# A change to a kernel

A Trainium2 kernel in raw Bass. Each change is traced through the code before it is run; then its result is given, and at the end why.

## The inputs

From the reference program:

~~~python
D_MODEL = 1024
BATCH = 1
SEQ = 512
DEPTH = 1
CTX_LEN = 256
GRID_W = 64
N_MOD = 6
ADA_SCALE = 0.5
LN_EPS = 1e-5
DN_ALPHA = (2 * DEPTH) ** 0.25
DN_BETA = (8 * DEPTH) ** -0.25
SSD_HEADS = 8
SSD_HEAD_DIM = 64
SSD_INNER = SSD_HEADS * SSD_HEAD_DIM
SSD_GROUPS = 2
SSD_STATE = 128
SSD_CONV = 3
SSD_CHUNK = 128
SSD_XBC = SSD_INNER + 2 * SSD_GROUPS * SSD_STATE
RWKV_HEADS = 4
RWKV_HEAD_DIM = 64
RWKV_WIDTH = RWKV_HEADS * RWKV_HEAD_DIM
RWKV_DECAY_LORA = 64
RWKV_ICLR_LORA = 64
RWKV_GATE_LORA = 128
RWKV_COLS = 3 * RWKV_WIDTH + 2 * RWKV_DECAY_LORA + 2 * RWKV_ICLR_LORA + RWKV_GATE_LORA
RWKV_LNX_EPS = 64e-5
GLA_HEADS = 4
GLA_KEY_DIM = 32
GLA_VAL_DIM = 64
GLA_K_WIDTH = GLA_HEADS * GLA_KEY_DIM
GLA_V_WIDTH = GLA_HEADS * GLA_VAL_DIM
GLA_GATE_LORA = 16
GLA_GATE_NORMALIZER = 16.0
GLA_CHUNK = 16
MIX_WIDTH = SSD_INNER + RWKV_WIDTH + GLA_V_WIDTH
N_EXPERTS = 64
TOP_K = 8
N_GROUPS = 8
TOPK_GROUPS = 4
EXPERT_DIM = 256
SHARED_DIM = 256
ROUTED_SCALE = 2.5
def setup_inputs(seed=0):
    out = dict(first_inputs(seed))
    for name, value in second_inputs(seed + 1).items():
        if name != "x":
            out[name + "_2"] = value
    return out
def setup_inputs(seed=0):
    import zlib
    import numpy as np
    out = dict(_drawn_inputs(seed))
    spreads = {}
    factors = {'ssd_conv_b': 3.512,
     'ssd_d': 3.195,
     'rwkv_w2': 3.695,
     'rwkv_a0': 6.4,
     'rwkv_kk': 2.67,
     'rwkv_lnx_w': 3.084,
     'rwkv_lnx_b': 4.662,
     'gla_norm_w': 2.88,
     'g_subln_2': 3.53,
     'g_ffn_2': 2.874,
     'g_final_2': 2.796}
    for name, (base, spread) in spreads.items():
        noise = np.random.default_rng([zlib.crc32(name.encode()), seed]).standard_normal(out[name].shape)
        drawn = base * np.exp(spread * noise) if base else spread * noise
        out[name] = jnp.asarray(drawn.astype(out[name].dtype))
    for name, factor in factors.items():
        out[name] = (out[name] * factor).astype(out[name].dtype)
    return out
~~~

## The kernel

This version passes the check below. Parts that the changes do not touch are left out, as marked.

~~~python
import numpy as np
import concourse.bass as bass
from concourse import mybir
from contextlib import ExitStack
F32 = mybir.dt.float32
I32 = mybir.dt.int32
ALU = mybir.AluOpType
ACT = mybir.ActivationFunctionType
AX = mybir.AxisListType
D = 1024
NIN = 3504
E05 = float(np.exp(-0.5))
ALPHA = float(2 ** 0.25)
def _const_mats():
    i = np.arange(128)
    s, t = i[:, None], i[None, :]
    m = {}
    for d in range(2):
        le = (s <= t) if d == 0 else (s >= t)
        lt = (s < t) if d == 0 else (s > t)
        gt = (s > t) if d == 0 else (s < t)
        b64 = s // 64 == t // 64
# ... lines 23 to 41 left out
    m["bd"] = s // 32 == np.arange(256)[None, :] // 64
    m["sw64"] = (s // 64 == t // 64) & ((s % 64 + 32) % 64 == t % 64)
    m["sw32"] = (s // 32 == t // 32) & ((s % 32 + 16) % 32 == t % 32)
    r0 = np.zeros((128, 128))
    r0[0] = 1
    m["row0"] = r0
    out, at, parts = {}, 0, []
# ... lines 49 to 54 left out
def _rope_tables():
    out = []
    for dim in (64, 32):
        half = dim // 2
        inv = 10000.0 ** (-np.arange(0, dim, 2, dtype=np.float32) / np.float32(dim))
        ang = np.arange(512, dtype=np.float32)[:, None] * inv.astype(np.float32)[None, :]
        c, s = np.cos(ang).T, np.sin(ang).T
        p = np.arange(128) % dim
        out.append(c[p % half])
        out.append(np.where((p < half)[:, None], -s[p % half], s[p % half]))
    return np.ascontiguousarray(np.stack(out, 1).astype(np.float32))
COLS = [("conv_w", 24), ("conv_b", 8), ("mu", 36), ("a0", 4), ("kk", 2), ("ka", 2), ("rk", 2),
        ("lnw", 2), ("lnb", 2), ("c", 8), ("cc", 8), ("g_mix", 16), ("g_ffn", 16), ("g_sub", 2),
        ("gla_w", 2), ("ssd_w", 4)]
ROWS = [("dtb", 16), ("alog", 16), ("ssd_d", 8), ("w0", 512), ("gb", 256), ("ln1w", 1024), ("ln1b", 1024),
        ("ln2w", 1024), ("ln2b", 1024), ("rb", 64), ("gfin", 1024), ("lam", 512)]
def _offsets(items):
    o, at = {}, 0
    for n, w in items:
        o[n] = (at, w)
        at += w
    return o, at
CO, CN = _offsets(COLS)
RO, RN = _offsets(ROWS)
class Queues:
    def __init__(self, nc, ctx):
        self.nc, self.ctx = nc, ctx
        self.q = {e: [] for e in ("pe", "act", "dve", "pool", "sp")}
        self.sem = {e: ctx.enter_context(nc.semaphore("s_" + e)) for e in ("pe", "act", "dve", "pool")}
        self.n = {e: 0 for e in self.sem}
        self.seen = {e: {} for e in self.q}
        self.dsem = [ctx.enter_context(nc.semaphore(f"s_dma{i}")) for i in range(48)]
        self.dn = [0] * 48
        self.dnext = 0
    def wait(self, e, *toks):
        for t in toks:
            if t is None:
                continue
            if isinstance(t, list):
                self.wait(e, *t)
                continue
            name, s, v = t
            if self.seen[e].get(name, 0) >= v:
                continue
            self.seen[e][name] = v
            self.q[e].append(lambda eng, s=s, v=v: eng.wait_ge(s, v))
    def op(self, e, fn, *toks, chain=None):
        self.wait(e, *toks)
        if (e != "pe" if chain is None else chain) and self.n[e]:
            self.wait(e, (e, self.sem[e], self.n[e]))
        self.n[e] += 1
        s = self.sem[e]
        self.q[e].append(lambda eng: fn(eng).then_inc(s, 1))
        return (e, s, self.n[e])
    def last(self, e):
        return (e, self.sem[e], self.n[e]) if self.n[e] else None
    def all(self):
        return [self.last(e) for e in self.sem]
    def dma(self, e, fn, *toks):
        i = self.dnext
        self.dnext = (i + 1) % 48
        s = self.dsem[i]
        if self.dn[i]:
            self.wait(e, (f"d{i}", s, self.dn[i]))
        self.wait(e, *toks)
        self.dn[i] += 16
        self.q[e].append(lambda eng: fn(eng).then_inc(s, 16))
        return (f"d{i}", s, self.dn[i])
    def barrier(self, engines=("pe", "act", "dve", "pool")):
        toks = self.all()
        for e in engines:
            self.wait(e, *toks)
    def emit(self):
        block = self.ctx.enter_context(self.nc.Block())
        for e, deco in (("sp", block.sync), ("act", block.scalar), ("dve", block.vector),
                        ("pool", block.gpsimd), ("pe", block.tensor)):
            lst = self.q[e]
            def body(eng, lst=lst):
                for f in lst:
                    f(eng)
            deco(body)
def run(*gens):
    gens = list(gens)
    while gens:
        for g in list(gens):
            try:
                next(g)
            except StopIteration:
                gens.remove(g)
class Ring:
    def __init__(self, K, buf, size):
        self.K, self.buf, self.size, self.pos, self.live = K, buf, size, 0, []
    def take(self, n):
        if self.pos + n > self.size:
            self.pos = 0
        a, b = self.pos, self.pos + n
        self.pos = b
        over = [x for x in self.live if x[0] < b and a < x[1]]
        self.live = [x for x in self.live if not (x[0] < b and a < x[1])]
        ent = [a, b, None]
        self.live.append(ent)
        for x in over:
            assert x[2] is not None, "ring slot still in use"
        return ent, self.buf[:, a:b], [x[2] for x in over]
    def load(self, srcs, n):
        ent, ap, over = self.take(n)
        toks = []
        for o, w, a, src in srcs:
            dst = ap[:, o:o + w]
            if a:
                dst = dst.rearrange("p (a b) -> p a b", a=a)
            toks.append(self.K.dma("sp", lambda e, dst=dst, src=src: e.dma_start(dst, src), over))
        return ent, ap, toks
def build(nc, A, out, DBG=None):
    ctx = ExitStack()
    with ctx:
        _program(nc, ctx, A, out, DBG)
def _program(nc, ctx, A, out, DBG):
    K = Queues(nc, ctx)
    op = K.op
    cmap, _ = _const_mats()
    def sb(name, shape, dt=F32, c=ctx):
        return c.enter_context(nc.sbuf_tensor(name, shape, dt))
    banks = [ctx.enter_context(nc.psum_tensor(f"ps{i}", [128, 512], F32)) for i in range(8)]
    free = [(b, None) for b in banks]
    def bank():
        b, tok = free.pop(0)
        K.wait("pe", tok)
        return b
    def give(b, *toks):
        free.append((b, list(toks)))
    def mm(o, l, r, *toks, start=True, stop=True, after=False):
        return op("pe", lambda e: e.matmul(o, l, r, start=start, stop=stop), *toks, chain=after)
    def tr(o, i, idn, *toks):
        return op("pe", lambda e: e.transpose(o, i, idn), *toks)
    def tt(o, a, b, alu, *toks, e="dve"):
        return op(e, lambda g: g.tensor_tensor(o, a, b, alu), *toks)
    def ts(o, a, s1, s2, o1, o2, *toks, e="dve"):
        if s2 is None:
            return op(e, lambda g: g.tensor_scalar(o, a, s1, None, o1), *toks)
        return op(e, lambda g: g.tensor_scalar(o, a, s1, s2, o1, o2), *toks)
    def stt(o, a, s, b, o1, o2, *toks):
        return op("dve", lambda g: g.scalar_tensor_tensor(out=o, in0=a, scalar=s, in1=b, op0=o1, op1=o2), *toks)
    def act(o, i, f, *toks, bias=None, scale=1.0, accum=None):
        kw = {"scale": scale}
        if bias is not None:
            kw["bias"] = bias
        if accum is not None:
            kw["accum_out"] = accum
        return op("act", lambda g: g.activation(o, i, f, **kw), *toks)
    def copy(o, i, *toks, e="dve"):
        if e == "act":
            return act(o, i, ACT.Copy, *toks)
        return op(e, lambda g: g.tensor_copy(o, i), *toks)
    def memset(o, v, *toks, e="pool"):
        return op(e, lambda g: g.memset(o, v), *toks)
    def recip(o, i, *toks):
        return op("dve", lambda g: g.reciprocal(o, i), *toks)
    def max8(o, i, *toks):
        return op("dve", lambda g: g.max(o, i), *toks)
    def strike(o, m, i, *toks):
        return op("dve", lambda g: g.match_replace(out=o, in_to_replace=m, in_values=i, imm_value=-3e38), *toks)
    def red(o, i, alu, *toks):
        return op("dve", lambda g: g.tensor_reduce(o, i, AX.X, alu), *toks)
    def dump(name, ap, *toks):
        if DBG is None or name not in DBG:
            return
        K.wait("sp", K.all())
        t = K.dma("sp", lambda e: e.dma_start(DBG[name], ap))
        for e in ("pe", "act", "dve", "pool"):
            K.wait(e, t)
    def bc(ap, n):
        return ap.unsqueeze(2).to_broadcast([ap.shape[0], ap.shape[1], n])
    def bcm(ap, n):
        return ap.unsqueeze(1).to_broadcast([ap.shape[0], n, ap.shape[1]])
    csb = sb("csb", [128, A["cst"].shape[1]])
    col = sb("col", [128, CN])
    xt = sb("xt", [128, 4, D])
    RS = 12288
    ringbuf = sb("ring", [128, RS])
    ring = Ring(K, ringbuf, RS)
# ... lines 236 to 238 left out
    def C(name):
        a, w = cmap[name]
        return csb[:, a:a + w]
    def cc(name, j=0, n=1):
        a = CO[name][0] + j
        return col[:, a:a + n]
    ident = C("ident")
    def rowload(dst, name, *toks, e="sp", j=0, n=None):
        a, w = RO[name]
        n = n or w
        src = A["rows"][:, a + j:a + j + n].partition_broadcast(128) if False else A["rows"][0:1, a + j:a + j + n].to_broadcast([128, n])
        return K.dma(e, lambda g: g.dma_start(dst, src), *toks)
    for e in ("pe", "dve", "act", "pool"):
        K.wait(e, t_cst, t_col)
    eps5 = sb("eps5", [128, 4])
    t_eps = memset(eps5[:, 0:1], 1e-5)
    memset(eps5[:, 1:2], 64e-5)
    memset(eps5[:, 2:3], 1e-6)
    t_eps = memset(eps5[:, 3:4], 1.0)
    K.wait("act", t_eps)
    EPS5, EPS64, EPS6, ONE = (eps5[:, j:j + 1] for j in range(4))
    stt6 = sb("stt6", [128, 2, 6])
    mv = sb("mv", [128, 2])
    rstd = sb("rstd", [128, 2])
    def ln_stats(src, *toks):
        for j in range(2):
            op("dve", lambda g, j=j: g.bn_stats(stt6[:, j, :], src[:, j * 512:(j + 1) * 512]), *toks)
        t = op("dve", lambda g: g.bn_aggr(mv[:, :], stt6[:, :, :]))
        t = act(rstd[:, 1:2], mv[:, 1:2], ACT.Sqrt, t, bias=EPS5)
        return recip(rstd[:, 0:1], rstd[:, 1:2], t)
    uT = sb("uT", [128, 8, 768])
    ym = uT[:, :, :].rearrange("p k t -> p (k t)")[:, 0:4096].rearrange("p (k t) -> p k t", k=8)
    modc = sb("modc", [128, 4, 8, 2])
    scv = sb("scv", [128, 8, 2])
    sig = sb("sigc", [128, 16])
    act(sig[:, 0:16], cc("c", 0, 16), ACT.Sigmoid)
    t = tt(sig[:, 0:16], sig[:, 0:16], cc("c", 0, 16), ALU.mult, K.last("act"))
    t_sc = copy(scv[:, :, :], sig[:, 0:16].rearrange("p (b k) -> p k b", b=2))
    def ada(sec, mrow, brow, g12=None):
        tb = K.dma("sp", lambda e: e.dma_start(brow[0:1, :], A["ada_b"][0:1, sec * D:(sec + 1) * D]), K.last("pe"))
        for h in range(2):
            w = sec * D + h * 512
            ent, wap, tk = ring.load([(0, 4096, 8, A["ada_w"][:, w:w + 512].rearrange("(k p) n -> p k n", p=128))], 4096)
            wv = wap.rearrange("p (k n) -> p k n", k=8)
            b = bank()
            mm(b[0:2, :], C("ones")[0:1, 0:2], brow[0:1, h * 512:(h + 1) * 512], tb, tk, t_sc, start=True, stop=False)
            for k in range(8):
                t = mm(b[0:2, :], scv[:, k, :], wv[:, k, :], start=False, stop=(k == 7))
            ent[2] = t
            t = act(mrow[0:2, h * 512:(h + 1) * 512], b[0:2, :], ACT.Copy, t, K.last("pe"))
            give(b, t)
            yield
        slot = {0: 0, 1: 1, 3: 2, 4: 3}.get(sec)
        if slot is not None:
            b = bank()
            for k in range(8):
                t = tr(b[:, 2 * k:2 * k + 2], mrow[0:2, k * 128:(k + 1) * 128], ident[0:2, 0:2], t)
            yield
            t = ts(modc[:, slot, :, :].rearrange("p k b -> p (k b)"), b[:, 0:16], 1.0 if slot in (1, 3) else 0.0, None, ALU.add, None, t)
            give(b, t)
        else:
            for h in range(2):
                b = bank()
                t = mm(b[:, :], C("row0")[0:2, :], mrow[0:2, h * 512:(h + 1) * 512], t)
                t2 = act(g12[:, 0 if sec == 2 else 1, h * 512:(h + 1) * 512], b[:, :], ACT.Copy, t)
                give(b, t2)
        yield
    with ExitStack() as s0:
# ... lines 307 to 324 left out
    xn = sb("xn", [128, 2, D], c=uctx)
    t_ctx = K.dma("sp", lambda e: e.dma_start(ctxt[:, :, :], A["ctx"].rearrange("(b p) d -> p b d", p=128)), K.all())
    t_mod = K.last("dve")
    xnt = [None, None]
    for b6 in range(6):
        src = ctxt[:, b6, :] if b6 < 2 else xt[:, b6 - 2, :]
        ln_stats(src, t_x, t_ctx)
        ts(xn[:, b6 % 2, :], src, mv[:, 0:1], rstd[:, 0:1], ALU.subtract, ALU.mult, xnt[b6 % 2])
        tn = K.last("dve")
        s = 1 if b6 < 2 else 0
        for hf in range(2):
# ... lines 336 to 354 left out
    def wload(c0, n):
        ent, wap, tk = ring.load([(0, 8 * n, 8, A["w_in"][:, c0:c0 + n].rearrange("(k p) n -> p k n", p=128))], 8 * n)
        return ent, wap.rearrange("p (k n) -> p k n", k=8), tk
    def proj_tok(wv, lo, n, b6, tk):
        b = bank()
        for k in range(8):
            t = mm(b[:, 0:n], uT[:, k, b6 * 128:(b6 + 1) * 128], wv[:, k, lo:lo + n], t_u, tk, start=(k == 0), stop=(k == 7))
        return b, t
    def proj_ch(wv, lo, n, tk, ctxtoo=True):
        b = bank()
        for k in range(8):
            t = mm(b[0:n, :], wv[:, k, lo:lo + n], uT[:, k, 256:768], t_u, tk, start=(k == 0), stop=(k == 7))
        b2 = None
        if ctxtoo:
            b2 = bank()
            for k in range(8):
                t = mm(b2[0:n, 0:256], wv[:, k, lo:lo + n], uT[:, k, 0:256], start=(k == 0), stop=(k == 7))
        return b, b2, t
    ent, wv, tk = wload(1536, 16)
# ... lines 374 to 377 left out
    ent[2] = K.last("pe")
# ... lines 379 to 381 left out
    act(sp1, sp1, ACT.Exp, scale=-1.0)
    t = act(sp1, sp1, ACT.Ln, bias=ONE)
    t_dt = stt(dtf, dtf, 0.0, sp1, ALU.max, ALU.add, t)
    ent, wv, tk = wload(0, 512)
# ... lines 386 to 389 left out
    ent[2] = K.last("pe")
    ent, wv, tk = wload(3248, 256)
# ... lines 392 to 395 left out
    ent[2] = K.last("pe")
    ent, wv, tk = wload(2832, 384)
# ... lines 398 to 401 left out
    b, b2, t = proj_ch(wv, 0, 128, tk)
    t1 = copy(gkT[:, 256:768], b[:, :], t, e="act")
    t2 = copy(gkT[:, 0:256], b2[:, 0:256], t, e="act")
    give(b, t1)
    give(b2, t2)
    ent[2] = K.last("pe")
    ent, wv, tk = wload(2704, 128)
    b, _, t = proj_ch(wv, 0, 128, tk, False)
    t1 = act(gqT[:, :], b[:, :], ACT.Copy, t, scale=32 ** -0.5)
    give(b, t1)
    ent[2] = t
    ent, wv, tk = wload(3216, 32)
    b, b2, t = proj_ch(wv, 0, 32, tk)
    t1 = copy(gdT[:, 256:768], b[0:32, :], t, e="act")
    t2 = copy(gdT[:, 0:256], b2[0:32, 0:256], t, e="act")
    give(b, t1)
    give(b2, t2)
    ent[2] = t
# ... lines 420 to 428 left out
        ent, wv, tk = wload(c0, w)
# ... lines 430 to 461 left out
        ent[2] = K.last("pe")
# ... lines 463 to 467 left out
    FW = [0, 1, 2, 3, 4, 5]
    BW = [1, 0, 5, 4, 3, 2]
    ORD = (FW, BW)
# ... lines 471 to 476 left out
    big, scr, over = ring.take(8704)
# ... lines 478 to 502 left out
        t1 = act(xst[:, u, :], b[:, :], ACT.Copy, t, K.last("dve"))
# ... lines 504 to 507 left out
        t2 = act(btk[:, u, :], b[:, 0:256], ACT.Copy, t)
# ... lines 509 to 572 left out
    seen = set()
# ... lines 574 to 604 left out
    big, scr, over = ring.take(8704)
# ... lines 606 to 618 left out
    t1 = K.dma("sp", lambda e: e.dma_start(gux[:, :], A["gux"]), K.all())
    t2 = K.dma("sp", lambda e: e.dma_start(gbr[:, :], A["rows"][0:1, RO["gb"][0]:RO["gb"][0] + 256]), K.all())
# ... lines 621 to 631 left out
    act(gf, gf, ACT.Exp, scale=-1.0)
# ... lines 633 to 635 left out
    def gla_unit(d, b6, first, s_in):
# ... lines 637 to 643 left out
        t3 = ts(cq[:, :], b[:, 0:128], 640.0, -640.0, ALU.min, ALU.max, t, K.last("act"))
        pe0 = K.last("pe")
        t2 = act(eq[:, 3, :], b[:, 384:512], ACT.Exp, t, pe0, K.last("dve"), scale=1.0 / 16)
# ... lines 647 to 657 left out
        S = Sg[:, d, :, :]
# ... lines 659 to 701 left out
    seen = set()
# ... lines 703 to 753 left out
        for lo, n_ in ((0, 512), (512, 256)):
# ... lines 755 to 761 left out
        for lo, n_ in ((0, 512), (512, 256)):
# ... lines 763 to 780 left out
    big, scr, over = ring.take(8192)
# ... lines 782 to 785 left out
    OPC = scr[:, 4096:5120].rearrange("p (a q t) -> p a q t", a=4, q=2)
    OPT = scr[:, 5120:6144].rearrange("p (a c) -> p a c", a=4)
    BV = sb("BV", [128, 256], c=s4)
    U0 = sb("U0", [128, 256], c=s4)
    TK = sb("TK", [128, 2, 128], c=s4)
    SA = sb("SA", [128, 256], c=s4)
    Hr = sb("Hr", [128, 2, 2, 64], c=s4)
    memset(Hr[:, :, :, :], 0.0, e="dve")
    def v4(x):
        return x.rearrange("p (h t) -> p h t", h=4)
    def hp(h):
        return slice(64 * (h % 2), 64 * (h % 2) + 64), h // 2
    def rw_unit(d, b6, first):
# ... lines 799 to 832 left out
        t_t = t
        def prod(i, j, msk, dst):
            b = bank()
            for h in (0, 2, 1, 3):
                ps_, q = hp(h)
                t = mm(b[:, h * 128:(h + 1) * 128], OPC[ps_, i, q, :], OPC[ps_, j, q, :], t_c, after=h == 1)
            t = tt(dst[:, :, :], v4(b[:, :]), bcm(C(msk), 4), ALU.mult, t)
            give(b, t)
            return t
# ... lines 842 to 915 left out
    seen = set()
# ... lines 917 to 925 left out
    t5 = tmp[:, 0:512]
    t6 = tmp2[:, 0:512]
    X = slice(256, 768)
# ... lines 929 to 956 left out
    K.barrier()
    s3.close()
    m1.close()
    g12 = sb("g12", [128, 2, D])
    with ExitStack() as s0:
        mrow = sb("mrow2", [2, D], c=s0)
        brow = sb("brow2", [1, D], c=s0)
        for s in (2, 3, 4, 5):
            run(ada(s, mrow, brow, g12))
        K.barrier()
    m2 = ExitStack()
    hT = sb("hT", [128, 8, 512], c=m2)
    fac = sb("fac", [128, 4, D], c=m2)
    wtok = sb("wtok", [128, 4, 64], c=m2)
    m3 = ExitStack()
    lnr = sb("lnr", [128, 4, D], c=m3)
    xn = sb("xn2", [128, 2, D], c=m3)
    rwt = sb("rwt", [128, 8, 64], c=m3)
    rb = sb("rb", [128, 64], c=m3)
    sel = sb("sel", [128, 64], c=m3)
    sco = sb("sco", [128, 64], c=m3)
    m8 = sb("m8", [128, 8, 8], c=m3)
    gs = sb("gs", [128, 32], c=m3)
    K.wait("sp", K.all())
    tl = [rowload(lnr[:, 0, :], "ln1w"), rowload(lnr[:, 1, :], "ln1b"),
          K.dma("sp", lambda e: e.dma_start(rwt[:, :, :], A["router_w"].rearrange("(k p) n -> p k n", p=128))),
          rowload(rb[:, :], "rb")]
    def out_proj(W, i, src, dst_fn):
        pass
    ents = []
    for hf in range(2):
        ent, wap, tk = ring.load([(0, 4096, 8, A["w_out"][:, hf * 512:(hf + 1) * 512].rearrange("(k p) n -> p k n", p=128))], 4096)
        wv = wap.rearrange("p (k n) -> p k n", k=8)
# ... lines 990 to 998 left out
        ent[2] = K.last("pe")
    def layer_norm(x, w, bb, *toks):
        ln_stats(x, *toks)
        ts(x, x, mv[:, 0:1], rstd[:, 0:1], ALU.subtract, ALU.mult)
        tt(x, x, w, ALU.mult, *toks)
        return tt(x, x, bb, ALU.add)
    xnt = [None, None]
    for i in range(4):
        layer_norm(xt[:, i, :], lnr[:, 0, :], lnr[:, 1, :], *tl)
        ln_stats(xt[:, i, :])
        tn = ts(xn[:, i % 2, :], xt[:, i, :], mv[:, 0:1], rstd[:, 0:1], ALU.subtract, ALU.mult, xnt[i % 2])
        for hf in range(2):
            b = bank()
            for k in range(4):
                t = tr(b[:, k * 128:(k + 1) * 128], xn[:, i % 2, (hf * 4 + k) * 128:(hf * 4 + k + 1) * 128], ident, tn)
            xnt[i % 2] = t
            for k in range(4):
                kk = hf * 4 + k
                t2 = act(hT[:, kk, i * 128:(i + 1) * 128], b[:, k * 128:(k + 1) * 128], ACT.Identity, t,
                         bias=modc[:, 2, kk, 0:1], scale=modc[:, 3, kk, 0:1])
            give(b, t2)
    t_h = K.last("act")
    dump("x1", xt[:, :, :])
    dump("hT", hT[:, :, :])
    for i in range(4):
# ... lines 1024 to 1037 left out
        tt(s3_, s3_, bc(gs[:, 24:32], 8), ALU.add)
        max8(gs[:, 8:16], sel[:, :])
        strike(sel[:, :], gs[:, 8:16], sel[:, :])
        ts(sel[:, :], sel[:, :], -2e38, None, ALU.is_lt, None)
        tt(sel[:, :], sel[:, :], sco[:, :], ALU.mult)
        red(gs[:, 0:1], sel[:, :], ALU.add)
        recip(gs[:, 1:2], gs[:, 0:1])
        ts(wtok[:, i, :], sel[:, :], gs[:, 1:2], 2.5, ALU.mult, ALU.mult)
    dump("wtok", wtok[:, :, :])
    K.barrier()
    m3.close()
    m4 = ExitStack()
    hid = sb("hid", [128, 2, 2, 512], c=m4)
    gsl = sb("gsl", [128, 2, 512], c=m4)
    hrel = [None, None]
    gi = 0
    for e in range(65):
        src = A["ew"][e] if e < 64 else A["sw"]
        ent, wap, tk = ring.load([(0, 6144, 0, src)], 6144)
        w1 = wap[:, 0:2048].rearrange("p (k n) -> p k n", k=8)
        w3 = wap[:, 2048:4096].rearrange("p (k n) -> p k n", k=8)
        w2 = wap[:, 4096:6144].rearrange("p (k n) -> p k n", k=2)
        H = hid[:, e % 2, :, :]
        for f in range(2):
            b = bank()
            for k in range(8):
                t = mm(b[:, :], w1[:, k, f * 128:(f + 1) * 128], hT[:, k, :], tk, t_h, start=(k == 0), stop=(k == 7))
            b2 = bank()
            for k in range(8):
                t2 = mm(b2[:, :], w3[:, k, f * 128:(f + 1) * 128], hT[:, k, :], start=(k == 0), stop=(k == 7))
            g = gsl[:, gi % 2, :]
            t = act(g, b[:, :], ACT.Silu, t, hrel[gi % 2])
            give(b, t)
            t = tt(H[:, f, :], g, b2[:, :], ALU.mult, t, t2)
            hrel[gi % 2] = t
            give(b2, t)
            gi += 1
        t_h2 = t
        for i in range(4):
            for n_ in range(2):
                b = bank()
                for f in range(2):
                    t = mm(b[:, :], H[:, f, i * 128:(i + 1) * 128], w2[:, f, n_ * 512:(n_ + 1) * 512], t_h2, start=(f == 0), stop=(f == 1))
                o = fac[:, i, n_ * 512:(n_ + 1) * 512]
                if e == 0:
                    t = ts(o, b[:, :], wtok[:, i, 0:1], None, ALU.mult, None, t)
                elif e < 64:
                    t = stt(o, b[:, :], wtok[:, i, e:e + 1], o, ALU.mult, ALU.add, t)
                else:
                    t = tt(o, b[:, :], o, ALU.add, t)
                give(b, t)
        ent[2] = K.last("pe")
    dump("fac", fac[:, :, :])
    K.barrier()
    m4.close()
# ... lines 1093 to 1102 left out
    m2.close()
    m6 = ExitStack()
    hT = sb("hT2", [128, 8, 512], c=m6)
    xn = sb("xn3", [128, D], c=m6)
    rope = sb("rope", [128, 4, 512], c=m6)
    t_rope = K.dma("sp", lambda e: e.dma_start(rope[:, :, :], A["rope"]), K.all())
    lamr = sb("lamr", [128, 512], c=m6)
    lms = sb("lms", [128, 8], c=m6)
# ... lines 1111 to 1122 left out
        tt(lms[:, 6 + l:7 + l], lms[:, 5:6], lms[:, 4:5], ALU.subtract, K.last("act"))
        ts(lms[:, 6 + l:7 + l], lms[:, 6 + l:7 + l], -li, None, ALU.add, None)
    def rms_rows(x, *toks):
        act(xn[:, :], x, ACT.Square, K.last("dve"), K.last("pe"), *toks, accum=mv[:, 0:1])
        act(rstd[:, 1:2], mv[:, 0:1], ACT.Sqrt, bias=EPS6, scale=1.0 / D)
        return recip(rstd[:, 0:1], rstd[:, 1:2], K.last("act"))
    def rms_T(gname, l):
        for i in range(4):
            rms_rows(xt[:, i, :])
            tn = ts(xn[:, :], xt[:, i, :], rstd[:, 0:1], None, ALU.mult, None, K.last("pe"))
            for hf in range(2):
                b = bank()
                for k in range(4):
                    t = tr(b[:, k * 128:(k + 1) * 128], xn[:, (hf * 4 + k) * 128:(hf * 4 + k + 1) * 128], ident, tn)
                for k in range(4):
                    kk = hf * 4 + k
                    t2 = act(hT[:, kk, i * 128:(i + 1) * 128], b[:, k * 128:(k + 1) * 128], ACT.Copy, t,
                             scale=cc(gname, l * 8 + kk))
                give(b, t2)
        return K.last("act")
    for l in range(2):
        t_h = rms_T("g_mix", l)
# ... lines 1145 to 1151 left out
        W2 = A["w_in_2"][l]
        def wl2(c0, n_):
            ent, wap, tk = ring.load([(0, 8 * n_, 8, W2[:, c0:c0 + n_].rearrange("(k p) n -> p k n", p=128))], 8 * n_)
            return ent, wap.rearrange("p (k n) -> p k n", k=8), tk
        rr = [None, None]
        n_ = 0
# ... lines 1158 to 1187 left out
        ent, wv, tk = wl2(3456, 8)
# ... lines 1189 to 1194 left out
        ent[2] = K.last("pe")
# ... lines 1196 to 1198 left out
        big, scr, over = ring.take(2048)
        for e in ("dve", "act", "pool"):
            K.wait(e, over)
        P = scr[:, 0:1024].rearrange("p (a b) -> p a b", a=2)
        PT = scr[:, 1024:2048].rearrange("p (a b c) -> p a b c", a=2, b=4)
        m8b = sb(f"m8b{l}", [128, 8], c=at)
        st = sb(f"st{l}", [128, 16], c=at)
        K.barrier()
        pn = 0
        def softmax(b, ns, bias, slot, k, *toks):
            p_ = P[:, slot, 0:ns]
            t = stt(p_, b[:, 0:ns], 0.125, bias, ALU.mult, ALU.add, *toks)
            give(b, t)
            red(st[:, k:k + 1], p_, ALU.max)
            t = ts(st[:, k:k + 1], st[:, k:k + 1], -1.0, None, ALU.mult, None)
            t = act(p_, p_, ACT.Exp, t, bias=st[:, k:k + 1], accum=st[:, k + 1:k + 2])
            return recip(st[:, k + 2:k + 3], st[:, k + 1:k + 2], t)
        for i in range(4):
            qs = slice(i * 128, (i + 1) * 128)
            ns = 128 * (i + 1)
            S_, W_, B_ = sc[:, 0:ns], wk[:, 0:ns], bi[:, 0:ns]
# ... lines 1220 to 1296 left out
        for hf in range(2):
# ... lines 1298 to 1313 left out
        gsl = sb(f"gsl{l}", [128, 2, 512], c=ff)
        t_h = rms_T("g_ffn", l)
# ... lines 1316 to 1336 left out
        for hf in range(2):
# ... lines 1338 to 1356 left out
    for i in range(4):
        rms_rows(xt[:, i, :])
        t = stt(xt[:, i, :], xt[:, i, :], rstd[:, 0:1], gfr, ALU.mult, ALU.mult, t_gf)
        t_o = K.dma("sp", lambda e, i=i: e.dma_start(od[:, i, :], xt[:, i, :]), t)
        K.wait("sp", t_o)
    for i in range(48):
        if K.dn[i]:
            K.wait("sp", (f"d{i}", K.dsem[i], K.dn[i]))
    m6.close()
    K.emit()
def _layout(I):
    a = {k: np.asarray(v) for k, v in I.items()}
    def colp(v):
        return v.reshape(-1, 128).T
# ... lines 1371 to 1383 left out
    def bdiag(x, n):
        k, m = x.shape[1:]
        o = np.zeros((n, 2 * m), x.dtype)
        for i in range(2):
            o[i * k:(i + 1) * k, i * m:(i + 1) * m] = x[i]
        return o
    def expert(w1, w3, w2):
        n = w1.shape[0]
        f = lambda w, k: w.reshape(n, k, 128, -1).transpose(0, 2, 1, 3).reshape(n, 128, -1)
        return np.concatenate([f(w1, 8), f(w3, 8), f(w2, 2)], 2)
    W = a["w_in_2"]
    ik = W[:, :, 1792:1824]
    w_in_2 = np.concatenate([W[:, :, 0:1024], W[:, :, 1832:2856], W[:, :, 1536:1792], ik, ik, ik, ik,
# ... lines 1397 to 1409 left out
def _declare(nc, arrays):
    return {k: nc.dram_tensor("in_" + k, v.shape, mybir.dt.from_np(v.dtype), kind="ExternalInput").ap()
            for k, v in arrays.items()}
def kernel(**inputs):
    import concourse.bacc as _bacc
    from concourse.bass_utils import run_bass_kernel_spmd as _run
    nc = _bacc.Bacc("TRN2", target_bir_lowering=False, num_devices=1)
    arrays = _layout(inputs)
    A = _declare(nc, arrays)
    out = nc.dram_tensor("out", (512, 1024), F32, kind="ExternalOutput").ap()
    build(nc, A, out)
    r = _run(nc, [{"in_" + k: v for k, v in arrays.items()}], core_ids=[0])
    return r.results[0]["out"].reshape(1, 512, 1024)
~~~

## The check

Each version is built for the chip and then run in the instruction-level simulator with its race detector on. The run must end, and the outputs must be finite and agree with the reference within bounds. A version can fail by a data race, a semaphore race, a deadlock, NaN or inf, wrong values, a read of memory that it has not written, or a refusal by the build. The simulator fills memory that was never written with NaN and refuses most reads of bytes that still belong to an earlier tile.

## Change 1, to the kernel above

~~~diff
--- before.py
+++ after.py
@@ -42,6 +42,11 @@
     m["bd"] = s // 32 == np.arange(256)[None, :] // 64
     m["sw64"] = (s // 64 == t // 64) & ((s % 64 + 32) % 64 == t % 64)
     m["sw32"] = (s // 32 == t // 32) & ((s % 32 + 16) % 32 == t % 32)
+    m["iota"] = t + 0 * s
+    m["one8"] = np.ones((128, 64))
+    ii = np.arange(128)[:, None]
+    m["ii"] = ii
+    m["tri64"] = (s < t)[:, 0:64]
     r0 = np.zeros((128, 128))
     r0[0] = 1
     m["row0"] = r0
@@ -83,9 +88,10 @@
         self.sem = {e: ctx.enter_context(nc.semaphore("s_" + e)) for e in ("pe", "act", "dve", "pool")}
         self.n = {e: 0 for e in self.sem}
         self.seen = {e: {} for e in self.q}
-        self.dsem = [ctx.enter_context(nc.semaphore(f"s_dma{i}")) for i in range(48)]
-        self.dn = [0] * 48
-        self.dnext = 0
+        self.dsem = [ctx.enter_context(nc.semaphore(f"s_dma{i}")) for i in range(56)]
+        self.dn = [0] * 56
+        self.dnext = [0, 0]
+        self.parts, self.tag = {}, ""
     def wait(self, e, *toks):
         for t in toks:
             if t is None:
@@ -101,29 +107,52 @@
     def op(self, e, fn, *toks, chain=None):
         self.wait(e, *toks)
         if (e != "pe" if chain is None else chain) and self.n[e]:
-            self.wait(e, (e, self.sem[e], self.n[e]))
+            self.wait(e, (self.tag + e, self.sem[e], self.n[e]))
         self.n[e] += 1
         s = self.sem[e]
         self.q[e].append(lambda eng: fn(eng).then_inc(s, 1))
-        return (e, s, self.n[e])
+        return (self.tag + e, s, self.n[e])
     def last(self, e):
-        return (e, self.sem[e], self.n[e]) if self.n[e] else None
+        return (self.tag + e, self.sem[e], self.n[e]) if self.n[e] else None
     def all(self):
         return [self.last(e) for e in self.sem]
     def dma(self, e, fn, *toks):
-        i = self.dnext
-        self.dnext = (i + 1) % 48
+        sw, hw = e == "pool", len(self.dsem) - len(self.dsem) // 7
+        i = self.dnext[sw]
+        self.dnext[sw] = (i + 1) % (len(self.dsem) - hw if sw else hw)
+        i += hw * sw
         s = self.dsem[i]
         if self.dn[i]:
-            self.wait(e, (f"d{i}", s, self.dn[i]))
+            self.wait(e, (f"{self.tag}d{i}", s, self.dn[i]))
         self.wait(e, *toks)
         self.dn[i] += 16
         self.q[e].append(lambda eng: fn(eng).then_inc(s, 16))
-        return (f"d{i}", s, self.dn[i])
+        return (f"{self.tag}d{i}", s, self.dn[i])
     def barrier(self, engines=("pe", "act", "dve", "pool")):
         toks = self.all()
         for e in engines:
             self.wait(e, *toks)
+    def part(self, name):
+        self.saved = (self.q, self.sem, self.n, self.seen, self.dsem, self.dn, self.dnext)
+        new = lambda n: self.ctx.enter_context(self.nc.semaphore(n))
+        if name not in self.parts:
+            self.parts[name] = ({e: new(f"{name}_{e}") for e in self.sem}, {e: 0 for e in self.sem},
+                                [new(f"{name}_d{i}") for i in range(14)], [0] * 14)
+        self.sem, self.n, self.dsem, self.dn = self.parts[name]
+        self.tag = name
+        self.q = {e: [] for e in self.q}
+        self.seen = {e: {} for e in self.q}
+        self.dnext = [0, 0]
+    def part_end(self, guard):
+        sub = self.q
+        self.q, self.sem, self.n, self.seen, self.dsem, self.dn, self.dnext = self.saved
+        self.tag = ""
+        for e in self.q:
+            def body(eng, e=e):
+                with guard(e, eng):
+                    for f in sub[e]:
+                        f(eng)
+            self.q[e].append(body)
     def emit(self):
         block = self.ctx.enter_context(self.nc.Block())
         for e, deco in (("sp", block.sync), ("act", block.scalar), ("dve", block.vector),
@@ -268,7 +297,7 @@
         return recip(rstd[:, 0:1], rstd[:, 1:2], t)
     uT = sb("uT", [128, 8, 768])
     ym = uT[:, :, :].rearrange("p k t -> p (k t)")[:, 0:4096].rearrange("p (k t) -> p k t", k=8)
-    modc = sb("modc", [128, 4, 8, 2])
+    modc = sb("modc", [128, 2, 8, 2])
     scv = sb("scv", [128, 8, 2])
     sig = sb("sigc", [128, 16])
     act(sig[:, 0:16], cc("c", 0, 16), ACT.Sigmoid)
@@ -288,7 +317,7 @@
             t = act(mrow[0:2, h * 512:(h + 1) * 512], b[0:2, :], ACT.Copy, t, K.last("pe"))
             give(b, t)
             yield
-        slot = {0: 0, 1: 1, 3: 2, 4: 3}.get(sec)
+        slot = {0: 0, 1: 1}.get(sec)
         if slot is not None:
             b = bank()
             for k in range(8):
@@ -300,7 +329,8 @@
             for h in range(2):
                 b = bank()
                 t = mm(b[:, :], C("row0")[0:2, :], mrow[0:2, h * 512:(h + 1) * 512], t)
-                t2 = act(g12[:, 0 if sec == 2 else 1, h * 512:(h + 1) * 512], b[:, :], ACT.Copy, t)
+                t2 = act(g12[:, {2: 0, 5: 1, 3: 2, 4: 3}[sec], h * 512:(h + 1) * 512], b[:, :], ACT.Identity, t,
+                         bias=1.0 if sec == 4 else 0.0)
                 give(b, t2)
         yield
     with ExitStack() as s0:
@@ -957,7 +987,7 @@
     K.barrier()
     s3.close()
     m1.close()
-    g12 = sb("g12", [128, 2, D])
+    g12 = sb("g12", [128, 4, D])
     with ExitStack() as s0:
         mrow = sb("mrow2", [2, D], c=s0)
         brow = sb("brow2", [1, D], c=s0)
@@ -965,7 +995,14 @@
             run(ada(s, mrow, brow, g12))
         K.barrier()
     m2 = ExitStack()
+    hD = nc.dram_tensor("h_rows", (512, D), F32, kind="Internal").ap()
+    yD = nc.dram_tensor("y_rows", (4096, D), F32, kind="Internal").ap()
+    t_hds = []
     hT = sb("hT", [128, 8, 512], c=m2)
+    w8 = sb("w8", [128, 4, 8], c=m2)
+    msk = sb("msk", [128, 4, 64], c=m2)
+    idx = sb("idx", [128, 96, 2], I32, c=m2)
+    ovi = sb("ovi", [1, 33], I32, c=m2)
     fac = sb("fac", [128, 4, D], c=m2)
     wtok = sb("wtok", [128, 4, 64], c=m2)
     m3 = ExitStack()
@@ -1006,16 +1043,17 @@
     for i in range(4):
         layer_norm(xt[:, i, :], lnr[:, 0, :], lnr[:, 1, :], *tl)
         ln_stats(xt[:, i, :])
-        tn = ts(xn[:, i % 2, :], xt[:, i, :], mv[:, 0:1], rstd[:, 0:1], ALU.subtract, ALU.mult, xnt[i % 2])
+        ts(xn[:, i % 2, :], xt[:, i, :], mv[:, 0:1], rstd[:, 0:1], ALU.subtract, ALU.mult, xnt[i % 2])
+        tt(xn[:, i % 2, :], xn[:, i % 2, :], g12[:, 3, :], ALU.mult)
+        tn = tt(xn[:, i % 2, :], xn[:, i % 2, :], g12[:, 2, :], ALU.add)
+        t_hd = K.dma("sp", lambda e, i=i, xn=xn: e.dma_start(hD[i * 128:(i + 1) * 128, :], xn[:, i % 2, :]), tn)
+        t_hds.append(t_hd)
         for hf in range(2):
             b = bank()
             for k in range(4):
                 t = tr(b[:, k * 128:(k + 1) * 128], xn[:, i % 2, (hf * 4 + k) * 128:(hf * 4 + k + 1) * 128], ident, tn)
-            xnt[i % 2] = t
-            for k in range(4):
-                kk = hf * 4 + k
-                t2 = act(hT[:, kk, i * 128:(i + 1) * 128], b[:, k * 128:(k + 1) * 128], ACT.Identity, t,
-                         bias=modc[:, 2, kk, 0:1], scale=modc[:, 3, kk, 0:1])
+            xnt[i % 2] = [t, t_hd]
+            t2 = act(hT[:, hf * 4:hf * 4 + 4, i * 128:(i + 1) * 128], v4(b[:, :]), ACT.Copy, t)
             give(b, t2)
     t_h = K.last("act")
     dump("x1", xt[:, :, :])
@@ -1038,55 +1076,262 @@
         tt(s3_, s3_, bc(gs[:, 24:32], 8), ALU.add)
         max8(gs[:, 8:16], sel[:, :])
         strike(sel[:, :], gs[:, 8:16], sel[:, :])
-        ts(sel[:, :], sel[:, :], -2e38, None, ALU.is_lt, None)
-        tt(sel[:, :], sel[:, :], sco[:, :], ALU.mult)
+        ts(msk[:, i, :], sel[:, :], -2e38, None, ALU.is_lt, None)
+        tt(sel[:, :], msk[:, i, :], sco[:, :], ALU.mult)
         red(gs[:, 0:1], sel[:, :], ALU.add)
         recip(gs[:, 1:2], gs[:, 0:1])
         ts(wtok[:, i, :], sel[:, :], gs[:, 1:2], 2.5, ALU.mult, ALU.mult)
     dump("wtok", wtok[:, :, :])
     K.barrier()
+    for e in K.sem:
+        K.wait(e, t_hds)
     m3.close()
+    BIG = 1048576.0
     m4 = ExitStack()
-    hid = sb("hid", [128, 2, 2, 512], c=m4)
+    BF = mybir.dt.bfloat16
+    rk = sb("rk", [128, 4, 96], c=m4)
+    jr = sb("jr", [128, 4, 64], c=m4)
+    val = sb("val", [128, 4, 96, 4], BF, c=m4)
+    eT = sb("eT", [64, 2, 512], c=m4)
+    ot = sb("ot", [64, 3, 32], c=m4)
+    nb = sb("nb", [64, 8], c=m4)
+    Pm = sb("Pm", [128, 3, 4, 128], BF, c=m4)
+    ixf = sb("ixf", [128, 96, 2], c=m4)
+    j8 = sb("j8", [128, 8, 64], c=m4)
+    iota = C("iota")
+    b = bank()
+    for i in range(4):
+        for i2 in range(i):
+            mm(b[:, 64 * i:64 * i + 64], C("ones"), msk[:, i2, :], K.last("dve"), start=(i2 == 0), stop=False)
+        t = mm(b[:, 64 * i:64 * i + 64], C("g128_1"), msk[:, i, :], K.last("dve"), start=(i == 0), stop=True)
+    mf = msk[:, :, :]
+    ts(rk[:, :, 0:64], mf, -BIG, BIG, ALU.mult, ALU.add)
+    t = tt(rk[:, :, 0:64], rk[:, :, 0:64], b[:, 0:256].rearrange("p (i e) -> p i e", i=4), ALU.add, t)
+    give(b, t)
+    for i in range(4):
+        op("dve", lambda g, i=i: g.tensor_tensor_scan(jr[:, i, :], C("one8"), msk[:, i, :], 0.0, ALU.mult, ALU.add))
+    tt(jr[:, :, :], jr[:, :, :], mf, ALU.subtract)
+    for i in range(4):
+        tt(j8[:, :, :], bcm(jr[:, i, :], 8), bc(iota[:, 0:8], 64), ALU.is_equal)
+        tt(j8[:, :, :], j8[:, :, :], bcm(wtok[:, i, :], 8), ALU.mult)
+        red(w8[:, i, :], j8[:, :, :], ALU.add)
+    b = bank()
+    for i in range(4):
+        t = mm(b[0:64, 0:1], msk[:, i, :], C("ones")[:, 0:1], start=(i == 0), stop=(i == 3))
+    ts(nb[:, 0:1], b[0:64, 0:1], 128.5, None, ALU.is_gt, None, t)
+    ts(nb[:, 1:2], b[0:64, 0:1], 256.5, None, ALU.is_gt, None)
+    t = ts(nb[:, 2:3], b[0:64, 0:1], 384.5, None, ALU.is_gt, None)
+    give(b, t)
+    tt(nb[:, 3:4], nb[:, 0:1], nb[:, 1:2], ALU.add)
+    t = tt(nb[:, 3:4], nb[:, 3:4], nb[:, 2:3], ALU.add)
+    b = bank()
+    t = mm(b[0:64, 0:1], C("tri64")[0:64, :], nb[:, 3:4], t)
+    t = copy(nb[:, 4:5], b[0:64, 0:1], t)
+    give(b, t)
+    tt(nb[:, 5:6], nb[:, 4:5], nb[:, 3:4], ALU.add)
+    O = ot[:, 0, :]
+    i32_ = iota[0:64, 0:32]
+    ts(O, i32_, nb[:, 4:5], None, ALU.is_ge, None)
+    ts(ot[:, 1, :], i32_, nb[:, 5:6], None, ALU.is_lt, None)
+    tt(O, O, ot[:, 1, :], ALU.mult)
+    ts(ot[:, 1, :], i32_, nb[:, 4:5], 1.0, ALU.subtract, ALU.add)
+    stt(ot[:, 1, :], ot[:, 1, :], -128.0, O, ALU.mult, ALU.mult)
+    t_O = K.last("dve")
+    b = bank()
+    mm(b[0:1, 0:32], C("ii")[0:64, :], O, t_O)
+    t = mm(b[0:1, 32:33], nb[:, 3:4], C("ones")[0:64, 0:1])
+    t_ov = copy(ovi[0:1, :], b[0:1, 0:33], t)
+    give(b, t_ov)
+    for q, src in enumerate((rk[:, :, 0:64], jr[:, :, :])):
+        b = bank()
+        for i in range(4):
+            t = tr(b[0:64, i * 128:(i + 1) * 128], src[:, i, :], ident, t_O)
+        t = copy(eT[:, q, :], b[0:64, :], t, e="act")
+        give(b, t)
+    b = bank()
+    for i in range(4):
+        mm(b[:, 32 * i:32 * i + 32], eT[:, 0, i * 128:(i + 1) * 128], O, t, start=True, stop=False)
+        t1 = mm(b[:, 32 * i:32 * i + 32], C("ones")[0:64, :], ot[:, 1, :], start=False, stop=True)
+    for i in range(4):
+        t2 = mm(b[:, 128 + 32 * i:160 + 32 * i], eT[:, 1, i * 128:(i + 1) * 128], O)
+    copy(rk[:, :, 64:96], b[:, 0:128].rearrange("p (i e) -> p i e", i=4), t2)
+    copy(val[:, :, 64:96, 2], b[:, 128:256].rearrange("p (i e) -> p i e", i=4))
+    copy(val[:, :, 0:64, 2], jr[:, :, :])
+    t = K.last("dve")
+    give(b, t)
+    memset(val[:, :, :, 3], 1.0, e="dve")
+    for i in range(4):
+        memset(val[:, i, :, 0], float(i), e="dve")
+        ts(val[:, i, :, 1], iota[:, 0:96], 0.0, C("ii"), ALU.mult, ALU.add)
+    t_val = K.last("dve")
+    bi_ = bank()
+    pmr = [None] * 3
+    pmt = [None] * 96
+    for n_ in range(96):
+        t = tt(Pm[:, n_ % 3, :, :], bcm(iota, 4), bc(rk[:, :, n_], 128), ALU.is_equal, pmr[n_ % 3])
+        for i in range(4):
+            t = mm(bi_[:, 4 * n_:4 * n_ + 4], Pm[:, n_ % 3, i, :], val[:, i, n_, :], t, t_val, start=(i == 0), stop=(i == 3))
+        pmr[n_ % 3] = t
+    R4 = bi_[:, 0:384].rearrange("p (b c) -> p b c", c=4)
+    off = sb("off", [128, 96], c=m4)
+    cvi = sb("cvi", [128, 96, 4], c=m4)
+    t = copy(cvi[:, :, :], R4, t)
+    give(bi_, t)
+    ts(off[:, :], cvi[:, :, 3], -BIG, BIG, ALU.mult, ALU.add)
+    stt(ixf[:, :, 0], cvi[:, :, 0], 128.0, cvi[:, :, 1], ALU.mult, ALU.add)
+    stt(ixf[:, :, 1], ixf[:, :, 0], 8.0, cvi[:, :, 2], ALU.mult, ALU.add)
+    tt(ixf[:, :, :], ixf[:, :, :], bc(off[:, :], 2), ALU.add)
+    t_ix = copy(idx[:, :, :], ixf[:, :, :])
+    dump("idx", ixf[:, :, :])
+    K.barrier()
+    m4.close()
+    m4 = ExitStack()
+    hid = sb("hid", [128, 2, 512], c=m4)
     gsl = sb("gsl", [128, 2, 512], c=m4)
-    hrel = [None, None]
-    gi = 0
-    for e in range(65):
-        src = A["ew"][e] if e < 64 else A["sw"]
-        ent, wap, tk = ring.load([(0, 6144, 0, src)], 6144)
-        w1 = wap[:, 0:2048].rearrange("p (k n) -> p k n", k=8)
-        w3 = wap[:, 2048:4096].rearrange("p (k n) -> p k n", k=8)
-        w2 = wap[:, 4096:6144].rearrange("p (k n) -> p k n", k=2)
-        H = hid[:, e % 2, :, :]
-        for f in range(2):
-            b = bank()
-            for k in range(8):
-                t = mm(b[:, :], w1[:, k, f * 128:(f + 1) * 128], hT[:, k, :], tk, t_h, start=(k == 0), stop=(k == 7))
-            b2 = bank()
-            for k in range(8):
-                t2 = mm(b2[:, :], w3[:, k, f * 128:(f + 1) * 128], hT[:, k, :], start=(k == 0), stop=(k == 7))
-            g = gsl[:, gi % 2, :]
-            t = act(g, b[:, :], ACT.Silu, t, hrel[gi % 2])
+    hg = sb("hg", [128, 3, D], c=m4)
+    hgT = sb("hgT", [128, 2, 8, 128], c=m4)
+    hd2 = sb("hd2", [128, 2, 256], c=m4)
+    hdT = sb("hdT", [128, 2, 2, 128], c=m4)
+    sl = sb("sl", [128, 2, 256], c=m4)
+    yb = sb("yb", [128, 3, D], c=m4)
+    t_hg = memset(hg[:, :, :], 0.0)
+    K.wait("pool", t_hds, t_ix, t_hg)
+    def block(n_, load_w, st):
+        g3, g2 = n_ % 3, n_ % 2
+        t_g = K.dma("pool", lambda e: e.indirect_dma_start(
+            out=hg[:, g3, :], out_offset=None, in_=hD, in_offset=bass.IndirectOffsetOnAxis(ap=idx[:, n_, 0:1], axis=0),
+            bounds_check=511, oob_is_err=False), st["hg"][g3])
+        yield
+        for q in range(2):
+            b = bank()
+            for k in range(4):
+                t = tr(b[:, k * 128:(k + 1) * 128], hg[:, g3, (q * 4 + k) * 128:(q * 4 + k + 1) * 128], ident, t_g, t_hg)
+            t2 = copy(hgT[:, g2, 4 * q:4 * q + 4, :], v4(b[:, :]), t, st["hgT"][g2], e="act" if q else "dve")
+            if q == 0:
+                ta = t2
+            give(b, t2)
+        st["hg"][g3] = t
+        yield
+        e1, wa, tk1 = load_w(0, 4096)
+        wv = wa.rearrange("p (k n) -> p k n", k=8)
+        b = bank()
+        for k in range(8):
+            t = mm(b[:, :], hgT[:, g2, k, :], wv[:, k, :], ta, t2, tk1, start=(k == 0), stop=(k == 7))
+        e1[2] = t
+        st["hgT"][g2] = t
+        t3 = act(sl[:, g2, :], b[:, 0:256], ACT.Silu, t, st["sl"][g2])
+        t4 = tt(hd2[:, g2, :], sl[:, g2, :], b[:, 256:512], ALU.mult, t3, st["hd2"][g2])
+        st["sl"][g2] = t4
+        give(b, t4)
+        yield
+        b = bank()
+        for q in range(2):
+            t = tr(b[:, q * 128:(q + 1) * 128], hd2[:, g2, q * 128:(q + 1) * 128], ident, t4)
+        st["hd2"][g2] = t
+        t = act(hdT[:, g2, :, :], b[:, 0:256].rearrange("p (q s) -> p q s", q=2), ACT.Copy, t, st["hdT"][g2])
+        give(b, t)
+        yield
+        e2, wb, tk2 = load_w(4096, 2048)
+        w2 = wb.rearrange("p (k n) -> p k n", k=2)
+        te = []
+        for q in range(2):
+            b = bank()
+            for k in range(2):
+                t5 = mm(b[:, :], hdT[:, g2, k, :], w2[:, k, q * 512:(q + 1) * 512], t, tk2, start=(k == 0), stop=(k == 1))
+            t6 = copy(yb[:, g3, q * 512:(q + 1) * 512], b[:, :], t5, st["yb"][g3], e="act" if q else "dve")
+            te.append(t6)
+            give(b, t6)
+        e2[2] = t5
+        st["hdT"][g2] = t5
+        t_s = K.dma("pool", lambda e: e.indirect_dma_start(
+            out=yD, out_offset=bass.IndirectOffsetOnAxis(ap=idx[:, n_, 1:2], axis=0), in_=yb[:, g3, :], in_offset=None,
+            bounds_check=4095, oob_is_err=False), *te)
+        st["yb"][g3] = t_s
+        st["all"].append(t_s)
+        yield
+    def fresh():
+        return {"hg": [None] * 3, "hgT": [None] * 2, "sl": [None] * 2, "hd2": [None] * 2, "hdT": [None] * 2,
+                "yb": [None] * 3, "all": []}
+    def static_w(e):
+        return lambda lo, n: ring.load([(0, n, 0, A["ew"][e][:, lo:lo + n])], n)
+    st = fresh()
+    live = []
+    for n_ in range(64 + 4):
+        for g in list(live):
+            if next(g, "end") == "end":
+                live.remove(g)
+        if n_ < 64:
+            g = block(n_, static_w(n_), st)
+            next(g)
+            live.append(g)
+    for g in live:
+        for _ in g:
+            pass
+    ent, wap, tk = ring.load([(0, 6144, 0, A["sw"])], 6144)
+    wv = wap[:, 0:4096].rearrange("p (k n) -> p k n", k=8)
+    w2 = wap[:, 4096:6144].rearrange("p (k n) -> p k n", k=2)
+    for f in range(2):
+        b = bank()
+        for k in range(8):
+            t = mm(b[:, :], wv[:, k, f * 128:(f + 1) * 128], hT[:, k, :], tk, t_h, start=(k == 0), stop=(k == 7))
+        b2 = bank()
+        for k in range(8):
+            t2 = mm(b2[:, :], wv[:, k, 256 + f * 128:384 + f * 128], hT[:, k, :], start=(k == 0), stop=(k == 7))
+        t = act(gsl[:, f, :], b[:, :], ACT.Silu, t)
+        give(b, t)
+        t = tt(hid[:, f, :], gsl[:, f, :], b2[:, :], ALU.mult, t, t2)
+        give(b2, t)
+    t_h2 = t
+    for i in range(4):
+        for n_ in range(2):
+            b = bank()
+            for f in range(2):
+                t = mm(b[:, :], hid[:, f, i * 128:(i + 1) * 128], w2[:, f, n_ * 512:(n_ + 1) * 512], t_h2, start=(f == 0), stop=(f == 1))
+            t = copy(fac[:, i, n_ * 512:(n_ + 1) * 512], b[:, :], t, e="act")
             give(b, t)
-            t = tt(H[:, f, :], g, b2[:, :], ALU.mult, t, t2)
-            hrel[gi % 2] = t
-            give(b2, t)
-            gi += 1
-        t_h2 = t
-        for i in range(4):
-            for n_ in range(2):
-                b = bank()
-                for f in range(2):
-                    t = mm(b[:, :], H[:, f, i * 128:(i + 1) * 128], w2[:, f, n_ * 512:(n_ + 1) * 512], t_h2, start=(f == 0), stop=(f == 1))
-                o = fac[:, i, n_ * 512:(n_ + 1) * 512]
-                if e == 0:
-                    t = ts(o, b[:, :], wtok[:, i, 0:1], None, ALU.mult, None, t)
-                elif e < 64:
-                    t = stt(o, b[:, :], wtok[:, i, e:e + 1], o, ALU.mult, ALU.add, t)
-                else:
-                    t = tt(o, b[:, :], o, ALU.add, t)
-                give(b, t)
-        ent[2] = K.last("pe")
+    ent[2] = K.last("pe")
+    K.barrier(("pe", "act", "dve", "pool", "sp"))
+    for e in K.q:
+        K.wait(e, t_ov, st["all"])
+    nreg = {}
+    def load_n(e):
+        def f(eng):
+            nreg[e] = eng.alloc_register("over_" + e)
+            eng.reg_load(nreg[e], ovi[0:1, 32:33])
+        K.q[e].append(f)
+    for e in K.q:
+        load_n(e)
+    ent, scr, over = ring.take(6144)
+    K.wait("sp", over)
+    mfree = free[:]
+    for i in range(32):
+        K.part("ov")
+        free[:] = [(b, None) for b in banks]
+        def dyn_w(lo, n, i=i, scr=scr):
+            def f(eng):
+                v = eng.value_load(ovi[0:1, i:i + 1], min_val=0, max_val=63)
+                return eng.dma_start(scr[:, lo:lo + n], A["ew"][bass.ds(v, 1), :, lo:lo + n].rearrange("o p n -> p (o n)"))
+            return [0, 0, None], scr[:, lo:lo + n], [K.dma("sp", f)]
+        so = fresh()
+        for _ in block(64 + i, dyn_w, so):
+            pass
+        for e in K.q:
+            K.wait(e, K.all(), so["all"])
+        K.part_end(lambda e, eng, i=i: eng.If_cmp(nreg[e], i, "IS_GT"))
+    free[:] = mfree
+    ent[2] = K.all()
+    K.barrier()
+    m4.close()
+    m4 = ExitStack()
+    yr = sb("yr", [128, 2, 4, D], c=m4)
+    yv = yD.rearrange("(i p j) d -> i p j d", p=128, j=8)
+    yt = [None, None]
+    for i in range(4):
+        for q in range(2):
+            t = K.dma("sp", lambda e, i=i, q=q: e.dma_start(yr[:, q, :, :], yv[i, :, 4 * q:4 * q + 4, :]), yt[q])
+            for j in range(4):
+                t2 = stt(fac[:, i, :], yr[:, q, j, :], w8[:, i, 4 * q + j:4 * q + j + 1], fac[:, i, :], ALU.mult, ALU.add, t)
+            yt[q] = t2
     dump("fac", fac[:, :, :])
     K.barrier()
     m4.close()
@@ -1103,8 +1348,8 @@
     m2.close()
     m6 = ExitStack()
     hT = sb("hT2", [128, 8, 512], c=m6)
-    xn = sb("xn3", [128, D], c=m6)
-    rope = sb("rope", [128, 4, 512], c=m6)
+    xn = g12[:, 1, :]
+    rope = g12[:, 2:4, :].rearrange("p a (b n) -> p (a b) n", b=2)
     t_rope = K.dma("sp", lambda e: e.dma_start(rope[:, :, :], A["rope"]), K.all())
     lamr = sb("lamr", [128, 512], c=m6)
     lms = sb("lms", [128, 8], c=m6)
@@ -1123,13 +1368,13 @@
         tt(lms[:, 6 + l:7 + l], lms[:, 5:6], lms[:, 4:5], ALU.subtract, K.last("act"))
         ts(lms[:, 6 + l:7 + l], lms[:, 6 + l:7 + l], -li, None, ALU.add, None)
     def rms_rows(x, *toks):
-        act(xn[:, :], x, ACT.Square, K.last("dve"), K.last("pe"), *toks, accum=mv[:, 0:1])
+        act(xn, x, ACT.Square, K.last("dve"), K.last("pe"), *toks, accum=mv[:, 0:1])
         act(rstd[:, 1:2], mv[:, 0:1], ACT.Sqrt, bias=EPS6, scale=1.0 / D)
         return recip(rstd[:, 0:1], rstd[:, 1:2], K.last("act"))
     def rms_T(gname, l):
         for i in range(4):
             rms_rows(xt[:, i, :])
-            tn = ts(xn[:, :], xt[:, i, :], rstd[:, 0:1], None, ALU.mult, None, K.last("pe"))
+            tn = ts(xn, xt[:, i, :], rstd[:, 0:1], None, ALU.mult, None, K.last("pe"))
             for hf in range(2):
                 b = bank()
                 for k in range(4):
@@ -1359,7 +1604,7 @@
         t = stt(xt[:, i, :], xt[:, i, :], rstd[:, 0:1], gfr, ALU.mult, ALU.mult, t_gf)
         t_o = K.dma("sp", lambda e, i=i: e.dma_start(od[:, i, :], xt[:, i, :]), t)
         K.wait("sp", t_o)
-    for i in range(48):
+    for i in range(len(K.dn)):
         if K.dn[i]:
             K.wait("sp", (f"d{i}", K.dsem[i], K.dn[i]))
     m6.close()
@@ -1390,7 +1635,8 @@
     def expert(w1, w3, w2):
         n = w1.shape[0]
         f = lambda w, k: w.reshape(n, k, 128, -1).transpose(0, 2, 1, 3).reshape(n, 128, -1)
-        return np.concatenate([f(w1, 8), f(w3, 8), f(w2, 2)], 2)
+        w13 = np.concatenate([w1.reshape(n, 8, 128, -1), w3.reshape(n, 8, 128, -1)], 3)
+        return np.concatenate([w13.transpose(0, 2, 1, 3).reshape(n, 128, -1), f(w2, 2)], 2)
     W = a["w_in_2"]
     ik = W[:, :, 1792:1824]
     w_in_2 = np.concatenate([W[:, :, 0:1024], W[:, :, 1832:2856], W[:, :, 1536:1792], ik, ik, ik, ik,
~~~

### Trace

1. Hunks in order.
- `_const_mats` gains `iota` (128 columns), `one8` (64), `ii` (1) and `tri64` (64).
- `Queues` gets 56 DMA semaphores split 48/8, a name tag, and `part`/`part_end` for guarded sub-programs with their own 4+14 semaphores.
- `modc` shrinks to two slots, and sections 3 and 4 go to `g12[:, 2]` and `g12[:, 3]`.
- `g12` grows to 4 rows. New buffers are DRAM `hD` and `yD`, and SBUF `w8`, `msk`, `idx`, `ovi`.
- `xn` is modulated row-wise and stored to `hD`; `hT` becomes a plain copy.
- Router: the mask is kept in `msk`.
- Expert loop: replaced by rank, one-hot and index building, 64 gathered blocks, the shared expert, 32 guarded overflow blocks, and a combine from `yD`.
- Tail: `xn` and `rope` alias `g12`, the final wait covers `len(K.dn)`, and the expert layout becomes w1|w3 per k.

2. Constants. `iota = t + 0*s` is [128,128] holding the column number, `ii` is the partition number, and `tri64[s,t]` is s<t. The packing lines are left out; widths already vary there (`bd` is 256). `C("g128_1")` is made in unseen lines; no verdict rests on it.

3. DMA semaphores. With 56, `hw = 56 - 8 = 48`. The pool uses indices 48..55 and SP 0..47. Each reuse waits for `self.dn[i]` on the issuing engine, so only one DMA per semaphore is in flight, which is what the Trainium skill's DMA page asks for. In a part, 14 - 2 = 12, so the pool uses 12 and 13. The total is 4+56+18 = 78, below 256.

4. Modulation. Formerly slot 2 (section 3) was the bias and slot 3 (section 4, plus 1.0) the scale. Now the multiply is by `g12[:, 3]` (section 4, bias 1.0) and the add is of `g12[:, 2]` (section 3). `row0` picks batch 0, as `0:1` did. Does a float bias of 1.0 on Identity build? The scalar engine page allows an immediate bias; how the builder lowers it is not visible, so it stays a small doubt.

5. `xn` reuse. At i=2, slot 0 is overwritten by DVE waiting on `xnt[0] = [t, t_hd]`; `wait` unpacks lists. The DMA lambda binds `xn=xn` and `i=i`, so the later rebinding of `xn` does no harm. `K.wait(e, t_hds)` precedes `m3.close()`. Closed.

6. Ranks. For i=2, the `ones` matmuls add masks 0 and 1 with start on i2=0, then the triangle adds mask 2 with start False. At i=0 the single matmul has start True. A later start clears bits in the whole bank but not data, and earlier column groups are finished. `rk` = rank where selected, else at least 1048576, exact in fp32.

7. The scan gives state*1 + mask, inclusive; subtracting the mask yields j in 0..7 for selected entries. `j8` is [128,8,64] on both broadcast inputs. Unselected entries have `wtok` 0, so `w8[token,j]` is the j-th weight.

8. Overflow table. The thresholds 128.5, 256.5 and 384.5 give up to 3 extra blocks. The worst total is 4096/129 = 31, within 32. `O[e,b]` is start<=b<end. `ot[:,1]` = -128*(b-start+1)*O, so the first extra block maps ranks 128..255 to 0..127. Unused blocks get `rk` 0 for every token and a nonsense but finite index (about -5e8, inside int32); is it used? Their guard `IS_GT` total is false, so no.

9. Index matmuls. `Pm` slot n_%3 waits for `pmr`. At n_=0, 50 and 95 the columns are 0:4, 200:204 and 380:384, inside 512. Operands are bf16 on both sides with integers at most 127, exact; the output is fp32. Empty slots give count 0, hence `off` = 1048576, beyond 511 and 4095; filled ones give token and token*8+j. `bi_` is read only after the last matmul, so no bank collision arises.

10. Would skipped gather rows be unwritten? `memset(hg[:, :, :], 0.0)` on pool fills all three slots, and the pool waits on `t_hg`. Later skips leave finite rows of an earlier block, whose outputs the scatter also skips.

11. Pipeline. Block 0: gather at n=0, transpose at 1, first matmul at 2, hidden transpose at 3, output at 4.
- `hg` slot 0 is retaken at n=3, after `st["hg"][0]` was set at 1.
- `hgT` slot 0 is retaken at 3, set at 2.
- `sl` is retaken at 4, set at 2; `hd2` at 4, set at 3.
- `hdT` is retaken at 5, set at 4; `yb` at 7, set at 4.
- Block 63 reaches its last stage at n=67, the final trip.
All dependences point backwards, so no cycle forms.

12. Ring. Each load's entry gets its token inside the same stage, before the next `take`, so the assertion holds. Positions: 0-4096, 4096-8192, 8192-10240, then a wrap to 0. The new layout puts w1 at columns 0:256 and w3 at 256:512 of each k, as `sl` and the second operand read; the shared expert uses `256 + f*128`. Fit with any other users of the layout is left out.

13. Late-bound names. The gather and scatter lambdas read `hg`, `idx`, `yb`, `hD`, `yD` at emit. No printed line rebinds them; `st`, which is rebound later, is only used while tracing and as a parameter. `dyn_w` binds `i` and `scr`.

14. Scatter races. Two scatters can be in flight, on different `yb` slots and distinct rows token*8+j, each named once. Would the detector compare whole tensors? The Trainium skill does not say; the addresses themselves are disjoint.

15. Parts. Executed parts are a prefix, since the guard is total > i, and `self.n` and `self.dn` carry over in step. Each part ends with every engine of `K.q`, SP included, waiting on `K.all()` and `so["all"]`; the next load into `scr` is therefore after the last PE read. Before part 0, the barrier names SP, and `st["all"]` and `t_ov` are waited on everywhere. Resetting `free` is safe with all banks idle, and the main list is restored. Each engine loads its count from `ovi` after `t_ov`.

16. Combine. `K.barrier()` omits SP before `yr` overwrites old buffers. Does SP run early? No main op follows the barrier that did include SP, and each taken part ends with SP's own waits. `yv` row (i*128+p)*8+j matches the scatter; 8 selections for each of 512 tokens fill all 4096 rows. `yr` slot reuse waits on `yt[q]`.

17. Aliases in `m6`. `rope` loads after `K.all()`, and `xn` is written by ACT after `K.last("dve")`. `g12` readers in lines 1093-1102 come earlier. Later hidden readers are not visible.

18. Space. The second `m4` is 4+4+12+8+2+2+2+12 = 46 KiB. With xt 16, ring 48, g12 16, uT 24, hT 16, fac 16 and about 3 small, that is about 185 KiB plus `csb` and left-out buffers. The full total cannot be formed.

19. Weighing. No certain fault was met. The riskiest new access is the SP read of `yD` after pool scatters, closed by `K.wait(e, t_ov, st["all"])` and, in each part, `K.wait(e, K.all(), so["all"])`. Residual doubts are the space sum, the immediate bias and the detector's view of indirect writes. The forecast is that the version passes.

Verdict before the run: it passes the check (chance of passing: 71 in 100).

### Result

The version passed the check.

## Why change 1 passed

A near version failed with a data race:

~~~text
RaceCondition: Single-core race (core 0)
WRITE(cvi) without proper synchronization with prior op READ(xn2) that updates s_dma2 to 32, but this WRITE only waited on s_dma2 >= 16. The prior op is SDMA packets on HWDGE queue of SP (qSPDynamicHW) engines 0,1,2,3,4,5,6,7,8,9,10,11,12,13,14,15 (#50 on engine 0).
Prior Instruction I-143 :  SP DMACopy wait:S[s_dve]>=1046 out=[dt.float32@h_rows_set+262144:[[1024, 128], [1, 1024]]] in=[dt.float32@xn2_set:[[2048, 128], [1, 1024]]] queue=qSPDynamicHW mode=Copy oob_is_err=True cce_op=AluOpType.bypass single_packet=False ant_dge_precooked=True  update:S[s_dma2]+=16
[cut]
~~~

From that version to this one:

~~~diff
--- before.py
+++ after.py
@@ -1084,4 +1084,6 @@
     dump("wtok", wtok[:, :, :])
     K.barrier()
+    for e in K.sem:
+        K.wait(e, t_hds)
     m3.close()
     BIG = 1048576.0
@@ -1257,5 +1259,5 @@
     for n_ in range(64 + 4):
         for g in list(live):
-            if next(g, None) is None and g.gi_frame is None:
+            if next(g, "end") == "end":
                 live.remove(g)
         if n_ < 64:
~~~

The easiest place to break is the release of `m3`. `xn2` lives there and is the source of the four `hD` stores. `K.barrier()` waits only on `K.all()`, whose tokens come from `self.sem`: pe, act, dve and pool. A DMA token is not among them. `xnt[i % 2] = [t, t_hd]` makes DVE wait for the stores of i=0 and 1 when their slots are refilled; those of i=2 and 3 have no later refill.

The near version lacked `for e in K.sem: K.wait(e, t_hds)` before `m3.close()`. Its message shows I-143, the store to `h_rows` at offset 262144 = 256*1024, so i=2, raising s_dma2 to 32. The write of `cvi`, a DVE copy in the following `m4`, had waited only for s_dma2 >= 16, while the freed `xn2` bytes had become `cvi`. Pool's later `K.wait("pool", t_hds, t_ix, t_hg)` does not hold DVE.

The passing version makes all four compute engines wait for all four stores before the bytes are reused. The rule comes from the code (what `all()` returns) and the message; the Trainium skill's page on DMA agrees that only the full completion count shows a transfer finished. The other hunk changes nothing: both tests remove a generator only once it is exhausted.

The trace in hindsight. The forecast was right. Step 5 decided it, quoting `K.wait(e, t_hds)` before `m3.close()`, though it did not say that `K.barrier()` leaves DMAs out, nor that the stores of i=2 and 3 are the exposed ones. Step 8's bound of 31 stands, although the cheapest case is 385 tokens for three extra blocks, not 129 for one. Step 12's positions assume a ring start at 0. Step 2 left `g128_1` to unseen lines. The pass settles, for the build and the simulator, the doubts over the immediate bias, the space sum and the detector's view of the scatters; a chip run is not run.

To carry over. When a change adds a DMA that reads a scoped buffer, check that every engine writing the reused bytes is ordered after that DMA's completion before its first write there, for instance by a wait on that DMA's token, its own or that of another engine it has waited for, since a barrier built from compute semaphores does not by itself cover a DMA that no compute engine has waited for; look first at the last trips, whose slots are never refilled.
